# A change to a kernel

A Trainium2 kernel in raw Bass. Each change is traced through the code before it is run; then its result is given, and at the end why.

## The inputs

From the reference program:

~~~python
D_MODEL = 1024
BATCH = 1
SEQ = 256
DEPTH = 2
HEAD_DIM = 64
N_MIX_HEADS = D_MODEL // HEAD_DIM
CONV_WIDTH = D_MODEL // 4
CONV_GROUPS = CONV_WIDTH // HEAD_DIM
RET_HEADS = (N_MIX_HEADS - CONV_GROUPS) // 2
MOBA_HEADS = N_MIX_HEADS - CONV_GROUPS - RET_HEADS
RET_WIDTH = RET_HEADS * HEAD_DIM
MOBA_WIDTH = MOBA_HEADS * HEAD_DIM
IN_COLS = 4 * RET_WIDTH + 3 * MOBA_WIDTH + 3 * CONV_WIDTH
CONV_K = 3
RET_CHUNK = 128
MOBA_BLOCK = 256
MOBA_TOPK = 3
MOBA_Q_CHUNK = 16
REL_BUCKETS = 32
REL_MAX_DIST = 128
ROPE_BASE = 10000.0
D_FF = 256 * ((8 * D_MODEL // 3 + 255) // 256)
DN_ALPHA = (2.0 * DEPTH) ** 0.25
DN_BETA = (8.0 * DEPTH) ** -0.25
LN_EPS = 1e-5
F32 = jnp.float32
CTX_LEN = 256
GRID_W = 64
N_Q_HEADS = 8
N_KV_HEADS = 2
GQA_GROUP = N_Q_HEADS // N_KV_HEADS
Q_WIDTH = N_Q_HEADS * HEAD_DIM
KV_WIDTH = N_KV_HEADS * HEAD_DIM
CONV_WIDTH_2 = D_MODEL - Q_WIDTH
CONV_KERNEL = 31
IN_COLS_2 = Q_WIDTH + 2 * KV_WIDTH + 2 * CONV_WIDTH_2
Q_BLOCK = 128
def setup_inputs(seed=0):
    out = dict(first_inputs(seed))
    for name, value in second_inputs(seed + 1).items():
        if name != "x":
            out[name + "_2"] = value
    return out
def setup_inputs(seed=0):
    import zlib
    import numpy as np
    out = dict(_drawn_inputs(seed))
    spreads = {}
    factors = {'rel_bias': 3.522,
     'q_gain_2': 8.0,
     'k_gain_2': 8.0,
     'conv_b_2': 3.861,
     'ln_g_2': 4.602,
     'ln_b_2': 5.14,
     'beta_attn_2': 5.265,
     'beta_conv_2': 5.383,
     'final_g_2': 2.825}
    for name, (base, spread) in spreads.items():
        noise = np.random.default_rng([zlib.crc32(name.encode()), seed]).standard_normal(out[name].shape)
        drawn = base * np.exp(spread * noise) if base else spread * noise
        out[name] = __import__('jax').numpy.asarray(drawn.astype(out[name].dtype))
    for name, factor in factors.items():
        out[name] = (out[name] * factor).astype(out[name].dtype)
    return out
~~~

## The kernel

This version passes the check below. Parts that the changes do not touch are left out, as marked.

~~~python
from collections import namedtuple
from contextlib import ExitStack
import concourse.bass as bass
import numpy as np
from concourse import mybir
F32 = mybir.dt.float32
I32 = mybir.dt.int32
U32 = mybir.dt.uint32
ALU = mybir.AluOpType
ACT = mybir.ActivationFunctionType
AX = mybir.AxisListType.X
P = 128
D = 1024
S = 256
TT = S // P
DK = D // P
L = 2
# ... lines 18 to 29 left out
CW2, TAPS2 = 512, 31
HALO = TAPS2 // 2
# ... lines 32 to 34 left out
EH, EK, TOPK = 8, 128, 16
PICKS = EH * TOPK
WORDS = 6
N_EXP = EK * EK
LOW = -3.0e38
RING = 8
MORE_ROWS = 3
BESIDE = RING + TT + MORE_ROWS
DMA_SCRATCH = 4096
(SLOT_ROWS, SLOT_G, SLOT_PROJ, SLOT_KV, SLOT_MORE, SLOT_W0B, SLOT_W1B, SLOT_QKT, SLOT_PROBS, SLOT_W0A, SLOT_W1A,
 SLOT_W2A, SLOT_W2B, SLOT_W3A, SLOT_W3B) = range(15)
SLOT_FROM_TO = [(0, 72), (0, 180), (0, 256), (0, 180), (0, 256), (0, 256), (0, 256), (0, 256), (0, 180), (24, 256), (24, 256),
                (76, 256), (76, 256), (76, 256), (76, 256)]
SLOTS_OF_CHUNK = [(SLOT_W0A, SLOT_W0B), (SLOT_W1A,), (SLOT_W2A, SLOT_W2B), (SLOT_W3A, SLOT_W3B)]
Fetch = namedtuple("Fetch", ["slot", "turn", "follows"])
def ring_plan(n_rows):
    last, of_row, turns = [-1] * len(SLOT_FROM_TO), [], [0] * len(SLOT_FROM_TO)
    for n in range(n_rows):
        slot = min((i for i, (a, b) in enumerate(SLOT_FROM_TO) if a <= n < b), key=lambda i: (last[i], i))
        of_row.append(Fetch(slot, turns[slot], last[slot]))
        last[slot] = n
        turns[slot] += 1
    return of_row, turns, last
ROW_AT, TURNS_TAKEN, LAST_USE = ring_plan(256)
# ... lines 59 to 68 stand in the diff
            free = [g for g in range(groups) if done[g] < TAPS2]
# ... lines 70 to 78 stand in the diff
    return i if i < RING else 2 + (i - RING) % (RING - 2)
FRESH = len(SLOT_FROM_TO) - BESIDE
ROWS_LANDED = [len(range(i, L * 2 * PICKS - LEFT, BESIDE)) + sum(left_slot(j) == i for j in range(LEFT)) for i in range(BESIDE)]
FOUND = [(0, 0, 1), (0, 1, 2)] + [(t, 2 * q, 2 * q + 2) for t in range(TT) for q in range(4) if t + q]
UPS = 3
WS = 4
WCOL = 4096
MODS_N, MODP, MODW = 6, 4, D // 4
MOD_SETUP, MOD_BESIDE = 2, 6
FRONT, SECOND, LOWER, UPPER, TAIL = range(5)
MOD_HOME = [FRONT, SECOND, SECOND, UPPER, LOWER, LOWER, TAIL, LOWER, UPPER, TAIL, LOWER, UPPER]
PAIRED_ROWS = [(0, 4, TOPK), (4, TOPK, 4)]
PAIRED = sum((a1 - a0) * nb for a0, a1, nb in PAIRED_ROWS)
# ... lines 92 to 95 left out
PER_LAYER = ("inputs_loaded rows_loaded late_rows_loaded stored groups_done dve_step silu_ready gates_loaded stat_ready "
             "root_ready norm_ready xT_ready cols_ready proj_ready conv_in_ready rot_ready qkT_ready max_ready probs_ready "
             "probsT_ready ret_ready conv_ready conv_read pad_ready diag_ready act_in_ready act_out_ready merged_ready "
# ... lines 99 to 105 left out
    def mark(self, *name):
        self.n += 1
        self.at[name] = self.n
        return 1
    def of(self, *name):
        return self.at[name]
class Banks:
    def __init__(self, pe, banks):
        self.pe, self.banks, self.i, self.read_out = pe, banks, 0, {}
    def take(self, sem, value):
        b = self.banks[self.i % len(self.banks)]
        self.i += 1
        self.hold(b, sem, value)
        return b
    def in_turn(self):
        n = len(self.banks)
        return [self.banks[(self.i + j) % n] for j in range(n)]
    def leave_out(self, b):
        self.banks, self.i = [x for x in self.in_turn() if x != b], 0
    def put_back(self, b):
        self.banks, self.i = [b] + self.in_turn(), 0
    def hold(self, b, sem, value):
        if b in self.read_out:
            self.pe.wait_ge(*self.read_out[b])
        self.read_out[b] = (sem, value)
class Count:
# ... lines 132 to 140 left out
    def leave(self, rounds):
        assert self.n - self.start == self.per, (self.n - self.start, self.per)
        self.n = self.start + self.per * rounds
        self.per = 0
def program(nc, A, out):
    with ExitStack() as ctx:
# ... lines 147 to 154 left out
        row_landed = [sem(f"row_landed{i}") for i in range(BESIDE)]
# ... lines 156 to 169 left out
        left_used = sem("left_used")
        beside_used = sem("beside_used")
# ... lines 172 to 200 left out
        ROWS = sbuf("ROWS", [P, RING, D])
# ... lines 202 to 222 left out
        PS = ctx.enter_context(nc.psum_tensor("PS", [P, 8, 512], F32))
# ... lines 224 to 239 left out
        def transposes(pe, s, banks, groups, name, src, n_k, sem_, base, width=P):
# ... lines 241 to 272 left out
        def small_rows(sp, l):
            sp.dma_start(COLR[0:TAPS2, :], A["conv_w_2"][l]).then_inc(small_loaded, 16)
            for i, name in enumerate(("conv_b_2", "beta_attn_2", "beta_conv_2")):
                sp.dma_start(COLR[TAPS2 + i:TAPS2 + i + 1, :], A[name].rearrange("(o l) n -> l o n", o=1)[l]).then_inc(small_loaded, 16)
# ... lines 277 to 302 left out
        def beside_slot(l, n):
            i = (l * 2 * PICKS + n) % BESIDE
            return ROWS[:, i, :] if i < RING else ACC[:, i - RING, :] if i < RING + TT else MORE[:, i - RING - TT, :]
        def beside_in(engine, l, n):
            n += l * 2 * PICKS
            engine.wait_ge(row_landed[n % BESIDE], 16 * (n // BESIDE + 1))
        def left_in(engine, i):
            slot = left_slot(i)
            beside = (L * 2 * PICKS - LEFT - 1 - slot) // BESIDE + 1
            engine.wait_ge(row_landed[slot], 16 * (beside + (1 if i < RING else 2 + (i - RING) // (RING - 2))))
        def left_fetch(i):
            m = PICKS - LEFT + i
            nc.gpsimd.indirect_dma_start(
                ROWS[:, left_slot(i), :], None, one_by_one, bass.IndirectOffsetOnAxis(IDXV[L - 1][:, m:m + 1], 0),
            ).then_inc(row_landed[left_slot(i)], 16)
# ... lines 318 to 378 left out
        COLR = G[0:TAPS2 + 3, 2 * HD + P:2 * HD + P + CW2]
        LNR = G[:, 2 * HD + P + CW2:2 * HD + P + 3 * CW2].rearrange("p (i n) -> p i n", i=2)
        def stream_buffers(ph, latent):
# ... lines 382 to 398 left out
            B["COLC"] = sbuf("COLC", [P, CW2 // P, TAPS2 + 3], at=ph)
# ... lines 400 to 402 left out
            B["U"] = AR[:, 0:2048].rearrange("p (j s) -> p j s", j=8)
            B["PAD"] = AR[:, 2048:2048 + 4 * (S + 2 * HALO)].rearrange("p (j s) -> p j s", j=4)
# ... lines 405 to 414 left out
            if latent:
                B["EARLY"] = {SLOT_ROWS: AR[:, 2 * D:4 * D], SLOT_G: G[:, 0:2 * D], SLOT_PROJ: B["PROJ2"][:, 0:2 * D],
# ... lines 417 to 451 left out
        def stream_pe_in(pe, s, banks, groups, B, beside=None, first=0, turned=0):
# ... lines 453 to 464 left out
            def turn_queries():
                pe.wait_ge(s.rot_ready, 1)
# ... lines 467 to 481 left out
        def context_mixer_pe(pe, s, banks, groups, B, beside):
            n = TT * QH
            nk, nb = S, S // P
            banks.leave_out(5)
            banks.hold(5, s.conv_ready, 2)
            for i in range(n + 3):
# ... lines 488 to 495 left out
                for k in range(3 * i, min(3 * i + 3, TAPS2)):
                    pe.wait_ge(s.diag_ready, k + 1)
                    if k == 0:
                        pe.wait_ge(s.pad_ready, 1)
                    ins = nc.tensor.matmul(PS[:, 5, 0:S], diag(k), B["PAD"][:, 3, k:k + S], start=k == 0, stop=k == TAPS2 - 1)
                    if k == TAPS2 - 1:
                        ins.then_inc(s.groups_done, groups.mark("conv"))
                if i in MOD_STEPS:
                    beside(banks, 1 + MOD_STEPS.index(i))
                if i == CONV_STEP:
                    pe.wait_ge(s.conv_ready, 2)
                    banks.put_back(5)
                    for t in range(TT):
                        b = banks.take(s.conv_read, t + 1)
                        for j in range(CW2 // P):
                            ins = nc.tensor.transpose(PS[:, b, j * P:(j + 1) * P], B["U"][:, j, t * P:(t + 1) * P], ident)
# ... lines 512 to 550 left out
            pe.wait_ge(s.merged_ready, 1)
# ... lines 552 to 567 left out
        def peer_pe(pe, s, banks, groups, B, heads, first=0):
# ... lines 569 to 604 left out
                        if h == h1 - 1:
                            ins.then_inc(s.groups_done, groups.mark("ps", t, u, c))
                            groups.at["ps", t, u, c, "bank"] = bs[c]
            return turn_h, queries, scores
        def latent_mixer_pe(pe, s, banks, groups, B, first):
            nb = 2 * S // P
            turn_h, queries, key_scores = peer_pe(pe, s, banks, groups, B, HEADS2, first)
            def score(i):
                t, h = divmod(i, QH)
                q0 = HD * (h % 2)
                b = banks.take(s.probs_ready, i + 1)
                nc.tensor.matmul(PS[:, b, 0:2 * S], B["QT"][q0:q0 + HD, h // 2, t * P:(t + 1) * P],
# ... lines 617 to 630 stand in the diff
                for kb in range(nb):
                    ins = nc.tensor.transpose(PS[:, b, kb * P:(kb + 1) * P], B["PR"][:, j % 2, kb * P:(kb + 1) * P], ident)
                ins.then_inc(s.groups_done, groups.mark("pT", j))
                groups.at["pT", j, "bank"] = b
            def sum_values(j):
                t, h = divmod(j, QH)
                pe.wait_ge(s.probsT_ready, j + 1)
                kv = h // (QH // KVH)
                for kb in range(nb):
                    ins = nc.tensor.matmul(PS[:, 6 + t, h * HD:(h + 1) * HD], B["PT"][:, j % 2, kb * P:(kb + 1) * P],
                                           B["V"][:, kb, kv * HD:(kv + 1) * HD], start=(kb == 0), stop=(kb == nb - 1))
                ins.then_inc(s.groups_done, groups.mark("pv", j))
            def turn_conv(t):
                b = banks.take(s.conv_read, t + 1)
                for j in range(CW2 // P):
                    ins = nc.tensor.transpose(PS[:, b, j * P:(j + 1) * P], B["U"][:, j, t * P:(t + 1) * P], ident)
                ins.then_inc(s.groups_done, groups.mark("convT", t))
                groups.at["convT", t, "bank"] = b
# ... lines 649 to 655 left out
                k0 = {"O": 0, "Y": 4}[name]
                pe.wait_ge(s.catT_ready, CAT_ORDER.index((name, t)) + 1)
                if (name, t) == ("O", 0):
                    weights_in(pe, s, 4 + c, first)
                b = banks.take(sem, value)
                matmul_rows(pe, b, (0, 512), lambda k: CT[:, k0 + k, t * P:(t + 1) * P],
                            lambda k: wslot(c, DK, 512)[:, k0 + k, :], 4).then_inc(s.groups_done, groups.mark("product", name, t, c))
                groups.at["product", name, t, c, "bank"] = b
            def turn_keys(g):
                b = banks.take(s.keysT_ready, g + 1)
                for h in range(4):
                    o = (g * 4 + h) * P
# ... lines 668 to 675 stand in the diff
                    score(i + 1)
# ... lines 677 to 694 stand in the diff
            turn_branch("Y", 0)
            turn_keys(1)
            for c in range(2):
                product("Y", 0, c, s.mix_read, c + 1)
            pe.wait_ge(s.act_out_ready, 2)
# ... lines 700 to 707 stand in the diff
            for c in range(2):
                product("Y", 1, c, s.y_read, 2 + c + 1)
            queries(0, 1)
            key_scores(0, 1)
            score(QH)
            score(QH + 1)
            for i in range(QH + 2, TT * QH + 2, 2):
                if i < TT * QH:
                    score(i)
                    score(i + 1)
                for j in (i - 2, i - 1):
                    turn_probs(j)
# ... lines 720 to 722 left out
            def second_turn():
                pe.wait_ge(s.merged_ready, 3)
# ... lines 725 to 734 left out
        def stream_sp(sp, s, groups, B, l, who, beside=None, first=0, left=False, before=None):
# ... lines 736 to 749 left out
            else:
                before()
                gates()
                if left:
                    sp.wait_ge(left_used, LEFT)
                    sp.dma_start(cs_dram[L - 1], H[:, 0, :]).then_inc(s.stored, 16)
                for c in range(4, 8):
                    last = {4: ("proj", 0, 1), 5: ("proj", 1, 1), 6: ("u", 3), 7: ("u", 7)}[c]
                    sp.wait_ge(s.groups_done, groups.of(*last))
                    late_chunk(c)
            sp.wait_ge(s.rot_ready, 1)
# ... lines 761 to 763 left out
        def root(act, s, n, i, scale, e):
            act.wait_ge(s.stat_ready, i + 1)
            nc.scalar.activation(rt[:, i % 2, 0:n], st[:, i % 2, 0:n], ACT.Sqrt, bias=eps[:, e:e + 1],
                                 scale=scale).then_inc(s.root_ready, 1)
        def stream_act_turn(act, s, groups, B, t):
            act.wait_ge(s.cols_ready, 1)
            for j in range(2):
                act.wait_ge(s.groups_done, groups.of("xT", t, j))
                for k in range(4 * j, 4 * j + 4):
                    ins = nc.scalar.activation(XT[:, k, t * P:(t + 1) * P], PS[:, groups.at["xT", t, j, "bank"], k % 4 * P:(k % 4 + 1) * P],
                                               ACT.Identity, bias=B["MODC"][:, k:k + 1], scale=B["MODC"][:, 8 + k:9 + k])
# ... lines 775 to 783 left out
        def stream_act_in(act, s, groups, B, nk, beside=None, left=False, turned=0, rooted=0):
# ... lines 785 to 800 left out
            for i, j in enumerate(range(8) if beside else U_ORDER):
# ... lines 802 to 806 left out
                if left and j == 0:
                    act.wait_ge(left_used, 2)
                nc.scalar.activation(B["U"][:, j, :], PS[:, b, 0:S], ACT.Identity if j < 4 else ACT.Sigmoid
# ... lines 810 to 813 left out
        def context_mixer_act(act, s, groups, B, beside):
            bank = bank_for(act, s, groups)
            n, nk = TT * QH, S
            def columns_in(name, k0, beta):
                for j in range(2):
                    b = bank(name, j)
                    for k in range(2 * j, 2 * j + 2):
                        ins = nc.scalar.activation(CT[:, k0 + k, :], PS[:, b, (k % 2) * S:(k % 2 + 1) * S], ACT.Copy,
                                                   scale=B["COLC"][:, k, beta:beta + 1])
                    ins.then_inc(s.catT_ready, 1)
            for i in range(n + 2):
                if i - 1 in MOD_STEPS:
                    beside(1 + MOD_STEPS.index(i - 1))
                if i == CONV_STEP - 1:
                    act.wait_ge(s.groups_done, groups.of("conv"))
                    nc.scalar.activation(B["U"][:, 3, :], PS[:, 5, 0:S], ACT.Identity, bias=B["COLC"][:, 3, TAPS2:TAPS2 + 1]).then_inc(s.conv_ready, 1)
                if i == CONV_STEP + 1:
                    root(act, s, TT, 3, 1.0, 0)
                if i == n:
                    act.wait_ge(s.act_in_ready, 1)
                    nc.scalar.activation(B["Y"], B["Y"], ACT.Silu).then_inc(s.act_out_ready, 1)
                if i < n:
# ... lines 836 to 838 left out
                    nc.scalar.activation(B["PR"][:, i % 2, 0:nk], PS[:, groups.at["score", i, "bank"], 0:nk], ACT.Exp,
                                         bias=B["NMAX"][:, i:i + 1], accum_out=B["SUM"][:, 0, i:i + 1]
# ... lines 841 to 847 left out
            columns_in("yT", 4, TAPS2 + 2)
# ... lines 849 to 858 left out
            columns_in("oT", 0, TAPS2 + 1)
# ... lines 860 to 894 left out
        def latent_mixer_act(act, s, groups, B, left, first_softmax):
# ... lines 896 to 898 left out
            def exps(i):
# ... lines 900 to 902 left out
                nc.scalar.activation(B["PR"][:, i % 2, 0:nk], PS[:, groups.at["score", i, "bank"], 0:nk], ACT.Exp,
                                     bias=B["NMAX"][:, i:i + 1], accum_out=B["SUM"][:, 0, i:i + 1]
# ... lines 905 to 910 left out
            def silu(t):
                act.wait_ge(s.act_in_ready, t + 1)
                nc.scalar.activation(B["Y"][:, t, :], B["Y"][:, t, :], ACT.Silu).then_inc(s.act_out_ready, 1)
            def branch_turned(name, t):
                b = bank("catT", name, t)
                k0, beta = {"O": (0, TAPS2 + 1), "Y": (4, TAPS2 + 2)}[name]
                for k in range(4):
                    ins = nc.scalar.activation(CT[:, k0 + k, t * P:(t + 1) * P], PS[:, b, k * P:(k + 1) * P], ACT.Copy,
                                               scale=B["COLC"][:, k, beta:beta + 1])
                ins.then_inc(s.catT_ready, 1)
            def keys_turned(g):
                b = bank("keys", g)
                nc.scalar.copy(B["KPT"][:, 4 * g:4 * g + 4, :].rearrange("p h k -> p (h k)"), PS[:, b, :]
                               ).then_inc(s.keysT_ready, 1)
            for i in range(0, QH + 2, 2):
                if i:
                    probs_turned(i - 2)
                    probs_turned(i - 1)
# ... lines 929 to 936 stand in the diff
                silu(t)
            keys_turned(0)
            branch_turned("Y", 0)
            root(act, s, 2, 4, 1.0 / CW2, 1)
            keys_turned(1)
            act.wait_ge(s.y_scale_ready, 1)
            if left:
                act.wait_ge(s.stored, 16)
            for c in range(2):
                b = bank("product", "O", 0, c)
                nc.scalar.activation(H[:, 0, c * 512:(c + 1) * 512], PS[:, b, :], ACT.Copy, scale=ri[:, 0, 0:1]).then_inc(s.y_read, 1)
            branch_turned("Y", 1)
            root(act, s, 1, 5, 1.0 / D, 1)
# ... lines 950 to 952 left out
            for b in (2, 3):
                act.wait_ge(*groups.at["left", b])
# ... lines 955 to 969 left out
            def second_h():
                act.wait_ge(s.score_read, 2 * heads_up_to(HEADS2, TT - 1, EH))
                act.wait_ge(s.merged_ready, 3)
                copy_h(s, 1)
            def second_scores(u):
                if u == 0:
                    act.wait_ge(s.scaled_rows_used, LAST_USE[SLOT_ROWS] + 1)
                scores_in(1, u)
            return {4: lambda: root(act, s, 2, 6, 1.0 / CW2, 1), 7: lambda: queries_in(0, 2), 9: lambda: scores_in(0, 2),
                    11: lambda: branch_turned("O", 1), 26: lambda: queries_in(0, 3), 27: lambda: root(act, s, 1, 7, 1.0 / D, 1),
                    29: lambda: scores_in(0, 3), 35: lambda: h_turned(1), 40: lambda: queries_in(1, 0), 47: lambda: queries_in(0, 4),
                    50: lambda: scores_in(0, 4), 57: lambda: queries_in(1, 1), 65: lambda: queries_in(1, 2),
                    73: lambda: queries_in(1, 3), 82: lambda: second_scores(0), 85: lambda: second_scores(1),
                    88: lambda: second_scores(2), 91: lambda: second_scores(3), 100: second_h}
        def copy_h(s, t):
            nc.scalar.copy(h_of(t), H[:, t, :]).then_inc(s.h_copied, 1)
        def softmax_act(act, s, B, t, h0, h1, searched):
            act.wait_ge(s.act_in_ready, searched)
            e = B["EI"][:, 2 + t, h0 * TOPK:h1 * TOPK]
            nc.scalar.activation(e, e, ACT.Exp).then_inc(s.act_out_ready, 1)
# ... lines 990 to 1004 stand in the diff
                    pool.wait_ge(s.groups_done, groups.of(*{0: ("xT", TT - 1, 1), 16: ("u", 7)}[k]))
                nc.gpsimd.tensor_scalar(diag(k), ident, B["COLC"][:, 3, k:k + 1], None, ALU.mult).then_inc(s.diag_ready, 1)
        def norm_steps(dve, s, link):
            cur = {"stat": 0}
            def statistic(ins):
                ins.then_inc(s.stat_ready, 1)
                cur["stat"] += 1
            def inverse(i, n):
                dve.wait_ge(s.root_ready, i + 1)
                link(nc.vector.reciprocal(ri[:, i % 2, 0:n], rt[:, i % 2, 0:n]))
                return ri[:, i % 2]
            def inverse_root(n, ins):
# ... lines 1017 to 1033 left out
        def stream_dve_cols(dve, s, groups, B):
# ... lines 1035 to 1038 left out
            nc.vector.tensor_copy(B["COLC"][:].rearrange("p j n -> p (j n)"), PS[:, b, 0:136]).then_inc(s.cols_ready, 1)
# ... lines 1040 to 1044 left out
        def left_sums(dve, i0, i1):
            for i in range(i0, i1):
                m = PICKS - LEFT + i
                left_in(dve, i)
                dve.wait_ge(*((left_used, i) if i else (beside_used, L * 2 * PICKS - LEFT)))
                nc.vector.scalar_tensor_tensor(H[:, 0, :], ROWS[:, left_slot(i), :], COEF[:, 0, m:m + 1], H[:, 0, :], ALU.mult, ALU.add
                                               ).then_inc(left_used, 1)
        def stream_dve_in(dve, s, link, norms, groups, B, SRC, l, latent, stage, left=False, turned=0):
# ... lines 1053 to 1056 left out
            if left:
                left_sums(dve, LEFT_SECOND, LEFT)
            dve.wait_ge(gains_loaded, 16 * 4 * (stage + 1))
            link(nc.vector.tensor_scalar(GAIN[:, 0, :], GAIN[:, 0, :], HD ** -0.5, None, ALU.mult))
            nc.vector.memset(B["PAD"][:, :, 0:HALO], 0.0)
            link(nc.vector.memset(B["PAD"][:, :, HALO + S:S + 2 * HALO], 0.0))
# ... lines 1063 to 1103 left out
            dve.sem_inc(s.rot_ready, 1)
            if not latent:
                dve.wait_ge(s.conv_in_ready, 8)
                nc.vector.tensor_tensor(B["PAD"][:, :, HALO:HALO + S], B["U"][:, 0:4, :], B["U"][:, 4:8, :], ALU.mult).then_inc(s.pad_ready, 1)
                dve.wait_ge(s.pad_ready, 1)
        def taps_for(s, link, B):
            def tap_step(k):
                for j in range(3):
                    tap = B["COLC"][:, j, k:k + 1]
                    if k == 0:
                        ins = nc.vector.tensor_scalar(B["U"][:, j, :], B["PAD"][:, j, 0:S], tap, B["COLC"][:, j, TAPS2:TAPS2 + 1], ALU.mult, ALU.add)
                    else:
                        ins = nc.vector.scalar_tensor_tensor(B["U"][:, j, :], B["PAD"][:, j, k:k + S], tap, B["U"][:, j, :], ALU.mult, ALU.add)
                if k < TAPS2 - 1:
                    link(ins)
                else:
                    ins.then_inc(s.conv_ready, 1)
            return tap_step
        def conv_for(dve, s, link, B):
            step_of = {}
            def pad(g):
                dve.wait_ge(s.conv_in_ready, 2 * g + 2)
                nc.vector.tensor_tensor(B["PAD"][:, g, HALO:HALO + S], B["U"][:, g, :], B["U"][:, 4 + g, :], ALU.mult).then_inc(s.pad_ready, 1)
            def taps(part):
                for g, k in part:
                    tap = B["COLC"][:, g, k:k + 1]
                    if k == 0:
                        dve.wait_ge(s.pad_ready, g + 1)
                        ins = nc.vector.tensor_scalar(B["U"][:, g, :], B["PAD"][:, g, 0:S], tap, B["COLC"][:, g, TAPS2:TAPS2 + 1], ALU.mult, ALU.add)
                    else:
                        dve.wait_ge(s.dve_step, step_of[g])
                        ins = nc.vector.scalar_tensor_tensor(B["U"][:, g, :], B["PAD"][:, g, k:k + S], tap, B["U"][:, g, :], ALU.mult, ALU.add)
                    ins.then_inc(s.dve_step, 1)
                    step_of[g] = link.count.next()
            def taps_done():
                dve.wait_ge(s.dve_step, link.count.value())
                dve.sem_inc(s.conv_ready, 1)
            return pad, taps, taps_done
        def context_mixer_dve(dve, s, link, norms, groups, B, SRC):
# ... lines 1143 to 1145 left out
            def conv_norm(step):
# ... lines 1147 to 1157 left out
                else:
                    dve.wait_ge(s.conv_read, TT)
                    link(nc.vector.tensor_tensor(B["Y"], B["Y"], LNR[:, 0:1, :].to_broadcast([P, TT, CW2]), ALU.mult))
                    nc.vector.tensor_tensor(B["Y"], B["Y"], LNR[:, 1:2, :].to_broadcast([P, TT, CW2]), ALU.add).then_inc(s.act_in_ready, 1)
            for i in range(n):
# ... lines 1163 to 1165 left out
                for k in range(3 * i, min(3 * i + 3, TAPS2)):
# ... lines 1167 to 1182 left out
            ins.then_inc(s.merged_ready, 1)
            dve.wait_ge(s.merged_ready, 1)
# ... lines 1185 to 1187 left out
            for t in range(TT):
# ... lines 1189 to 1196 left out
                nc.vector.tensor_tensor(SRC[:, t, :], SRC[:, t, :], H[:, t, :], ALU.add).then_inc(s.merged_ready, 1)
                dve.wait_ge(s.merged_ready, 2 + t)
# ... lines 1199 to 1201 left out
        def latent_mixer_dve(dve, s, link, norms, groups, B, SRC):
            statistic, inverse, _, _ = norms
            pad, taps, taps_done = conv_for(dve, s, link, B)
# ... lines 1205 to 1212 left out
            def conv_norm(t, r):
# ... lines 1214 to 1217 left out
                nc.vector.tensor_tensor(B["Y"][:, t, :], B["Y"][:, t, :], LNR[:, 1, :], ALU.add).then_inc(s.act_in_ready, 1)
# ... lines 1219 to 1221 left out
            def merge_heads(t):
                dve.wait_ge(s.groups_done, groups.of("pv", t * QH + QH - 1))
                link(nc.vector.reciprocal(B["SUM"][:, 1, t * QH:(t + 1) * QH], B["SUM"][:, 0, t * QH:(t + 1) * QH]))
                nc.vector.tensor_tensor(B["O"][:, t, :].rearrange("p (h d) -> p h d", h=QH),
                                        PS[:, 6 + t, :].rearrange("p (h d) -> p h d", h=QH),
                                        B["SUM"][:, 1, t * QH:(t + 1) * QH].rearrange("p (h o) -> p h o", o=1).to_broadcast([P, QH, HD]), ALU.mult
                                        ).then_inc(s.merged_ready, 1)
                dve.wait_ge(s.merged_ready, 2 * t + 1)
# ... lines 1230 to 1233 left out
                nc.vector.scalar_tensor_tensor(H[:, t, cols], PS[:, groups.at["product", name, t, c, "bank"], :], scale,
                                               H[:, t, cols], ALU.mult, ALU.add).then_inc(s.mix_read, 1)
            def onto_x(t):
                nc.vector.tensor_tensor(SRC[:, t, :], SRC[:, t, :], H[:, t, :], ALU.add).then_inc(s.merged_ready, 1)
                dve.wait_ge(s.merged_ready, 2 * t + 2)
            def scaled_h(t, i):
                r = inverse(i, 1)
                link(nc.vector.scalar_tensor_tensor(H[:, t, :], SRC[:, t, :], r[:, 0:1], B["ROW"][2], ALU.mult, ALU.mult))
            def shifted_h(t):
                nc.vector.tensor_tensor(H[:, t, :], H[:, t, :], B["ROW"][1], ALU.add).then_inc(s.h_ready, 1)
            pad(0)
            pad(1)
# ... lines 1246 to 1259 stand in the diff
            r = inverse(3, TT)
            conv_norm(0, r)
            conv_norm(1, r)
            dve.wait_ge(s.act_out_ready, 1)
            statistic(squares(B["Y"][:, 0, :], 4, 1))
            dve.wait_ge(s.gates_loaded, 16 * 3)
            link(nc.vector.tensor_scalar(B["ROW"][2], B["ROW"][2], 1.0, None, ALU.add))
            r = inverse(4, 2)
            dve.sem_inc(s.y_scale_ready, 1)
            for c in range(2):
                add_product("Y", 0, c, r[:, 1:2])
            dve.wait_ge(s.mix_read, 2)
# ... lines 1272 to 1299 left out
        def search_for(dve, s, link, B, heads, latent, silus):
# ... lines 1301 to 1325 left out
            def packed(n, h0, h1, picks):
                tf, jf, ei, shift = B["TF"][:, 2 * h0:2 * h1, :], B["JF"][:, :, picks], B["EI"][:, 0:2, picks], B["J"][:, :, picks]
                word = B["TI"][:, 2 * h0:2 * h1, 0:WORDS].bitcast(F32)
                last = TOPK - 2 * WORDS
                link(nc.vector.scalar_tensor_tensor(word, tf[:, :, WORDS:2 * WORDS], 256.0, tf[:, :, 0:WORDS], ALU.mult, ALU.add))
                link(nc.vector.scalar_tensor_tensor(word[:, :, 0:last], tf[:, :, 2 * WORDS:TOPK], 65536.0, word[:, :, 0:last], ALU.mult, ALU.add))
# ... lines 1332 to 1354 left out
            def search_pairs(t, h0, h1):
# ... lines 1356 to 1403 left out
                nc.vector.tensor_tensor(ei, B["BV"][:, these], B["BV"][:, these, 0:1].to_broadcast([P, n, TOPK]), ALU.subtract
                                        ).then_inc(s.act_in_ready, 1)
            def softmax_tail(t, h0, h1, done):
                n, picks = h1 - h0, slice(h0 * TOPK, h1 * TOPK)
                dve.wait_ge(s.act_out_ready, silus + 1 + done)
# ... lines 1409 to 1415 left out
        with ExitStack() as ph:
# ... lines 1417 to 1449 left out
            def bias_pe(pe, banks):
                s, groups = layers[0], of_setup
                pe.wait_ge(s.late_rows_loaded, 12 * 16)
                for h in range(MOBA_H):
                    b = banks.take(s.score_read, h + 1)
                    nc.tensor.matmul(PS[:, b, 0:NB], flip, HANK[h], start=True, stop=True).then_inc(s.groups_done, groups.mark("bias", h))
                    groups.at["bias", h, "bank"] = b
# ... lines 1457 to 1461 left out
            def bias_act(act):
                s, groups = layers[0], of_setup
                for h in range(MOBA_H):
                    act.wait_ge(s.groups_done, groups.of("bias", h))
                    nc.scalar.copy(HANK[h], PS[:, groups.at["bias", h, "bank"], 0:NB]).then_inc(s.score_read, 1)
# ... lines 1467 to 1526 left out
            def context_dve_cols(dve):
# ... lines 1528 to 1533 left out
                nc.vector.tensor_copy(BC["COLC"][:].rearrange("p j n -> p (j n)"), PS[:, groups.at["cols", "bank"], 0:136]).then_inc(s.cols_ready, 1)
# ... lines 1535 to 1549 left out
            def context_sp(sp):
# ... lines 1551 to 1574 left out
                sp.wait_ge(s.merged_ready, 1 + TT)
# ... lines 1576 to 1649 left out
            def context_pool(pool):
                s, groups = layers[1], of_context
                pool.wait_ge(consts_loaded, 16)
                stream_pool(pool, s, groups, BC)
        with ExitStack() as ph:
# ... lines 1655 to 1662 left out
            SUM = sbuf("SUM1", [P, 2, 2 * MOBA_H], at=ph)
# ... lines 1664 to 1692 left out
            NPC = len(PROJ_CH)
# ... lines 1694 to 1700 left out
            def first_pe(pe):
                for l in range(L):
# ... lines 1703 to 1748 left out
                    pe.wait_ge(s.rot_ready, 1)
# ... lines 1750 to 1769 left out
                    for i in range(MOBA_H + 2):
                        if i < MOBA_H:
                            q0, pair = HD * (i % 2), i // 2
                            b = banks.take(s.act_in_ready, i + 1)
# ... lines 1774 to 1797 left out
                    pe.wait_ge(s.merged_ready, 1)
                    transposes(pe, s, banks, groups, "yT", lambda t, k: YR[:, t, k * P:(k + 1) * P], 3, s.catT_ready, 0)
                    pe.wait_ge(s.merged_ready, 2)
                    transposes(pe, s, banks, groups, "oT", lambda t, k: YM[:, t, k * P:(k + 1) * P], 3, s.catT_ready, 2)
                    pe.wait_ge(s.catT_ready, 4)
                    pe.wait_ge(s.conv_ready, 1)
# ... lines 1804 to 1812 left out
                    for t in range(TT):
# ... lines 1814 to 1821 left out
                        if t == 1:
                            pe.wait_ge(beside_used, 2 * PICKS * l + EARLY + TURNED + (RET_H + MOBA_H) * PER_HEAD + LATE)
# ... lines 1824 to 1838 left out
                    def down(i, r, last=False):
                        pe.wait_ge(down_loaded[r], 16 * (downs_before(l, r) + i // 2 + 1))
                        pe.wait_ge(s.hidden_ready, i + 1)
                        for t in range(TT):
                            for n in range(2):
                                for j in range(2):
                                    ins = nc.tensor.matmul(PS[:, 4 + 2 * t + n, :], HG[r][:, j, t * P:(t + 1) * P],
                                                           wslot(2 + r, 2, D)[:, j, n * 512:(n + 1) * 512], start=False,
                                                           stop=last and j == 1, skip_group_check=True)
                            if last and t == 0:
# ... lines 1849 to 1854 left out
                    down(PAIRS - 1, (PAIRS - 1) % 2, last=True)
            def first_sp(sp):
                for l in range(L):
# ... lines 1858 to 1868 left out
                    last = [("proj", c, 1) for c in range(NPC)]
# ... lines 1870 to 1872 left out
                    for c in range(4, 10):
                        sp.wait_ge(s.groups_done, groups.of(*last[c - 4]))
# ... lines 1875 to 1893 left out
                    if l == L - 1:
                        sp.wait_ge(s.act_in_ready, MOBA_H)
# ... lines 1896 to 1916 left out
                    if l == 0:
                        sp.wait_ge(beside_used, 2 * PICKS)
                        sp.dma_start(cs_dram[l], PROD[:]).then_inc(s.stored, 16)
            def first_act(act):
# ... lines 1921 to 1932 left out
                for l in range(L):
# ... lines 1934 to 1952 left out
                    act.wait_ge(s.rot_ready, 1)
# ... lines 1954 to 1961 left out
                    for i in range(MOBA_H):
                        act.wait_ge(s.max_ready, i + 1)
                        nc.scalar.activation(PR[:, i % 2, 0:P], PR[:, i % 2, 0:P], ACT.Exp, bias=NM[:, 2 * i:2 * i + 1],
                                             accum_out=SUM[:, 0, i:i + 1])
                        nc.scalar.activation(PR[:, i % 2, P:3 * P], PR[:, i % 2, P:3 * P], ACT.Exp, bias=NM[:, 2 * i + 1:2 * i + 2],
# ... lines 1967 to 1985 left out
                    for i in range(PAIRS):
                        if i == len(DOTS) - 1:
                            act.wait_ge(beside_used, 2 * PICKS * l + PICKS)
# ... lines 1989 to 1997 left out
            def first_dve(dve):
# ... lines 1999 to 2001 left out
                for l in range(L):
# ... lines 2003 to 2009 left out
                    def dots(n, h):
                        for m in range(taken["dots"], taken["dots"] + n):
                            beside_in(dve, l, m)
                            nc.vector.tensor_tensor_reduce(beside_slot(l, m), beside_slot(l, m), h, 1.0, 0.0, ALU.mult, ALU.add,
                                                           DOT[:, 0, m:m + 1]).then_inc(beside_used, 1)
                        taken["dots"] += n
                    def sums(n):
                        for m in range(taken["sums"], taken["sums"] + n):
                            slot, coef, total = beside_slot(l, PICKS + m), COEF[:, 0, m:m + 1], H[:, 0, :] if l else PROD[:]
                            beside_in(dve, l, PICKS + m)
                            if m == 0:
                                nc.vector.tensor_scalar(total, slot, coef, None, ALU.mult).then_inc(beside_used, 1)
                            else:
                                dve.wait_ge(beside_used, 2 * PICKS * l + PICKS + m)
                                nc.vector.scalar_tensor_tensor(total, slot, coef, total, ALU.mult, ALU.add).then_inc(beside_used, 1)
# ... lines 2025 to 2038 left out
                    ins.then_inc(s.rot_ready, 1)
                    dots(TURNED, in_psum)
                    dve.wait_ge(s.conv_in_ready, 6)
                    dve.wait_ge(s.rot_ready, 1)
# ... lines 2043 to 2052 left out
                    nc.vector.tensor_tensor(CT[:, 6:8, :], CT[:, 6:8, :], CONV[:, 0:2, :], ALU.mult).then_inc(s.conv_ready, 1)
# ... lines 2054 to 2075 left out
                    def scores(i):
# ... lines 2077 to 2081 left out
                        ins.then_inc(s.act_in_ready, 1)
                        dve.wait_ge(s.act_in_ready, i + 1)
# ... lines 2084 to 2091 left out
                    nc.vector.tensor_tensor(YR, YR, PROJ[:, :, RG:RG + RW], ALU.mult).then_inc(s.merged_ready, 1)
# ... lines 2093 to 2102 left out
                    nc.vector.tensor_tensor(YM.rearrange("p t (h d) -> p t h d", h=MOBA_H),
                                            PS[:, 4:6, 0:MW].rearrange("p t (h d) -> p t h d", h=MOBA_H),
                                            spread(SUM[:, 1, :]), ALU.mult).then_inc(s.merged_ready, 1)
# ... lines 2106 to 2165 left out
                    for t in range(TT):
                        if t:
                            sums(PICKS - (LEFT if l else 0) - taken["sums"])
# ... lines 2169 to 2177 left out
            def first_pool(pool):
                for l in range(L):
                    fetches = 2 * PICKS - (LEFT if l else 0)
                    for n in range(fetches):
# ... lines 2182 to 2187 left out
                        if l == 0 and n == RING:
# ... lines 2189 to 2194 left out
                        if l * 2 * PICKS + n >= BESIDE:
                            pool.wait_ge(beside_used, l * 2 * PICKS + n - BESIDE + 1)
# ... lines 2197 to 2199 left out
                        ).then_inc(row_landed[(l * 2 * PICKS + n) % BESIDE], 16)
# ... lines 2201 to 2222 left out
        def keys_pe_turn(pe, s, banks, groups):
            pe.wait_ge(s.rot_ready, 2)
            transposes(pe, s, banks, groups, "kT", lambda t, k: KD[:, t, k].rearrange("p c d -> p (c d)"), KVH, s.qkT_ready, 3)
        def keys_sp(sp, s, B):
            sp.wait_ge(s.picks_ready, TT * EH)
            sp.wait_ge(s.scaled_rows_used, max(LAST_USE[i] for i in (SLOT_ROWS, SLOT_G, SLOT_PROBS)) + 1)
# ... lines 2229 to 2235 left out
        def keys_act_rows(act, s, groups, B):
            act.wait_ge(s.cols_ready, 2)
            for j in range(DK // 2):
                act.wait_ge(s.groups_done, groups.of("kxT", j))
                for k in range(2):
                    ins = nc.scalar.activation(XT[:, 2 * j + k, :], PS[:, groups.at["kxT", j, "bank"], k * S:(k + 1) * S], ACT.Identity,
                                               bias=B["MODC"][:, 2 * j + k:2 * j + k + 1], scale=B["MODC"][:, 8 + 2 * j + k:9 + 2 * j + k])
# ... lines 2243 to 2250 left out
        def keys_dve(dve, s, link, groups, B, statistic, inverse, step):
# ... lines 2252 to 2276 left out
            else:
# ... lines 2278 to 2281 left out
                ins.then_inc(s.rot_ready, 1)
# ... lines 2283 to 2292 left out
        with ExitStack() as ph:
# ... lines 2294 to 2297 left out
            def latent_pe(pe):
                for l in range(L):
                    s, groups = layers[l], of_layer[l]
                    if l == 0:
                        pe.wait_ge(cleared, 3)
                        banks = Banks(pe, [0, 1, 2, 3, 4, 5])
                        for b in (4, 5):
                            banks.hold(b, layers[1].down_read, TT + 1)
                        stream_pe_cols(pe, s, banks, groups, 1)
                    else:
                        banks = ahead
                        banks.banks, banks.i = banks.in_turn() + [0, 1], 0
                    stream_pe_in(pe, s, banks, groups, B, first=L + 2 + l, turned=l)
                    later = latent_mixer_pe(pe, s, banks, groups, B, L + 2 + l)
                    for b in (4, 5):
                        banks.hold(b, s.sums_added, 1)
                    for n in range(TT * PICKS):
                        if n in later:
                            later[n]()
                        if n == PICKS:
                            for b in (0, 1):
                                banks.hold(b, s.sums_added, 2)
                            for b in (2, 3):
                                banks.read_out[b] = (s.rows_used, PICKS)
# ... lines 2322 to 2330 left out
                        if l + 1 < L and n == NEXT_COLS:
                            ahead = Banks(pe, [2, 3, 4, 5])
                            ahead.read_out = dict(banks.read_out)
# ... lines 2334 to 2345 left out
            def latent_sp(sp):
                for l in range(L):
                    s, groups = layers[l], of_layer[l]
                    def before():
                        if l == 0:
                            sp.wait_ge(beside_used, L * 2 * PICKS - LEFT)
# ... lines 2352 to 2354 left out
                    stream_sp(sp, s, groups, B, l, 0, first=1, left=l == 0, before=before)
# ... lines 2356 to 2359 left out
                    if l + 1 < L:
                        sp.wait_ge(s.rot_ready, 2)
# ... lines 2362 to 2374 left out
            def latent_act(act):
                for l in range(L):
                    s, groups = layers[l], of_layer[l]
                    stream_act_in(act, s, groups, B, 2 * S, left=l == 0, turned=1)
# ... lines 2379 to 2429 left out
            def latent_dve(dve):
# ... lines 2431 to 2435 left out
                for l in range(L):
                    s, groups, link = layers[l], of_layer[l], links[l]
                    statistic, inverse = norms[l][0:2]
                    stream_dve_in(dve, s, link, norms[l], groups, B, X, l, True, 1 + l, left=l == 0, turned=TT - l)
# ... lines 2440 to 2476 left out
                        if l + 1 < L and n == NEXT_STAT:
                            dve.wait_ge(cleared, 4)
                            stream_dve_stat(dve, norms[l + 1], X, 0)
                        if l + 1 < L and n == NEXT_NORM:
                            stream_dve_norm(dve, layers[l + 1], norms[l + 1], B, X, 0)
                        if l + 1 < L and n == NEXT_READ:
                            stream_dve_cols(dve, layers[l + 1], of_layer[l + 1], B)
                    onto_stream(1)
                    if l + 1 < L:
                        nc.vector.tensor_scalar(BASE[:], BASE[:], float(N_EXP), None, ALU.add)
                stream_dve_stat(dve, norms[L - 1], X, 1)
                final(1)
# ... lines 2489 to 2496 stand in the diff
                            SLOT_W0A: [(s.groups_done, groups.of("product", "O", 1, 0))], SLOT_W1A: [(s.groups_done, groups.of("product", "O", 1, 1))],
                            **{i: [(s.groups_done, groups.of("pq", 1, 1))] for i in (SLOT_W2A, SLOT_W2B)},
                            **{i: [(s.groups_done, groups.of("pq", 1, 3))] for i in (SLOT_W3A, SLOT_W3B)},
                            SLOT_MORE: [(layers[0].sums_added, TT)] if l else [(beside_used, L * 2 * PICKS - LEFT)]}
                    for n in range(TT * PICKS):
                        t, m = divmod(n, PICKS)
                        if l == 0 and n == PICKS:
                            clear_layer(pool, 1)
                        if m % TOPK == 0:
                            pool.wait_ge(s.picks_ready, n // TOPK + 1)
                        fetch = ROW_AT[n]
                        if fetch.follows >= 0:
                            pool.wait_ge(s.scaled_rows_used, fetch.follows + 1)
                        else:
                            for which, count in free[fetch.slot]:
# ... lines 2512 to 2611 left out
~~~

## The check

Each version is built for the chip and then run in the instruction-level simulator with its race detector on. The run must end, and the outputs must be finite and agree with the reference within bounds. A version can fail by a data race, a semaphore race, a deadlock, NaN or inf, wrong values, a read of memory that it has not written, or a refusal by the build. The simulator fills memory that was never written with NaN and refuses most reads of bytes that still belong to an earlier tile.

## Change 1, to the kernel above

~~~diff
--- before.py
+++ after.py
@@ -59,10 +59,9 @@
 NSCALE = 4
 U_ORDER = (0, 4, 1, 5, 2, 6, 3, 7)
 QK_TURN = 6
-PE_GROUP = 3
-PE_TAPS = (0, 6, 12, 18, 24, TAPS2)
+VECTOR_GROUPS = 4
 def tap_plan(parts):
-    done, before, plan = [0] * PE_GROUP, None, []
+    done, before, plan = [0] * VECTOR_GROUPS, None, []
     for n, groups in parts:
         plan.append([])
         for _ in range(n):
@@ -70,9 +69,9 @@
             g = min(free, key=lambda g: (g == before, done[g], g))
             plan[-1].append((g, done[g]))
             done[g], before = done[g] + 1, g
-    assert done == [TAPS2] * PE_GROUP, done
+    assert done == [TAPS2] * VECTOR_GROUPS, done
     return plan
-TAP_PLAN = tap_plan([(12, 2), (14, 3), (14, 3), (14, 3), (14, 3), (25, 3)])
+TAP_PLAN = tap_plan([(12, 2), (16, 3), (12, 4), (12, 4), (12, 4), (60, 4)])
 LEFT = 26
 LEFT_FIRST, LEFT_SECOND = 5, 8
 def left_slot(i):
@@ -617,14 +616,6 @@
                                  B["KT"][q0:q0 + HD, h // (QH // KVH), 0:2 * S], start=True, stop=True
                                  ).then_inc(s.groups_done, groups.mark("score", i))
                 groups.at["score", i, "bank"] = b
-            def taps(ks):
-                for k in ks:
-                    pe.wait_ge(s.diag_ready, k + 1)
-                    if k == 0:
-                        pe.wait_ge(s.pad_ready, PE_GROUP + 1)
-                    ins = nc.tensor.matmul(PS[:, 5, 0:S], diag(k), B["PAD"][:, PE_GROUP, k:k + S], start=k == 0, stop=k == TAPS2 - 1)
-                    if k == TAPS2 - 1:
-                        ins.then_inc(s.groups_done, groups.mark("conv"))
             def turn_probs(j):
                 pe.wait_ge(s.probs_ready, j + 1)
                 b = banks.take(s.probsT_ready, j + 1)
@@ -668,8 +659,6 @@
                     ins = nc.tensor.transpose(PS[:, b, h * P:(h + 1) * P], B["KEYS"][:, o:o + P], ident)
                 ins.then_inc(s.groups_done, groups.mark("keys", g))
                 groups.at["keys", g, "bank"] = b
-            banks.leave_out(5)
-            banks.hold(5, s.conv_ready, 2)
             for i in range(0, QH + 2, 2):
                 if i < QH:
                     score(i)
@@ -677,18 +666,17 @@
                 if i:
                     turn_probs(i - 2)
                     turn_probs(i - 1)
-                taps(range(PE_TAPS[i // 2], PE_TAPS[i // 2 + 1]))
                 if i:
                     sum_values(i - 2)
                     sum_values(i - 1)
-            pe.wait_ge(s.conv_ready, 2)
-            banks.put_back(5)
-            for t in range(TT):
-                turn_conv(t)
             pe.wait_ge(s.merged_ready, 1)
+            banks.banks, banks.i = banks.in_turn() + [6], 0
             turn_branch("O", 0)
             for c in range(2):
                 product("O", 0, c, s.y_read, c + 1)
+            pe.wait_ge(s.conv_ready, 1)
+            for t in range(TT):
+                turn_conv(t)
             pe.wait_ge(s.late_rows_loaded, 16 * 2)
             turn_keys(0)
             pe.wait_ge(s.act_out_ready, 1)
@@ -700,8 +688,7 @@
             turn_branch("Y", 1)
             for b in (2, 3):
                 groups.at["left", b] = banks.read_out[b]
-            banks.read_out[6] = (s.merged_ready, 1)
-            banks.banks, banks.i = [b for b in banks.in_turn() if b not in (2, 3)] + [6], 0
+            banks.banks, banks.i = [b for b in banks.in_turn() if b not in (2, 3)], 0
             turn_h(0)
             queries(0, 0)
             key_scores(0, 0)
@@ -929,8 +916,6 @@
                 if i < QH:
                     exps(i)
                     exps(i + 1)
-            act.wait_ge(s.groups_done, groups.of("conv"))
-            nc.scalar.activation(B["U"][:, 3, :], PS[:, 5, 0:S], ACT.Identity, bias=B["COLC"][:, 3, TAPS2:TAPS2 + 1]).then_inc(s.conv_ready, 1)
             branch_turned("O", 0)
             root(act, s, TT, 3, 1.0, 0)
             for t in range(TT):
@@ -990,15 +975,15 @@
         def diag(k):
             side = (CT if k < 16 else XT)[:].rearrange("p k s -> p (k s)")
             return side[:, (k % 16) * P:(k % 16 + 1) * P]
-        def stream_pool(pool, s, groups, B, left=False):
-            if left:
-                for i in range(LEFT):
-                    if i >= RING:
-                        pool.wait_ge(left_used, i - RING + 3)
-                    else:
-                        last = L * 2 * PICKS - LEFT - 1
-                        pool.wait_ge(beside_used, last - (last - left_slot(i)) % BESIDE + 1)
-                    left_fetch(i)
+        def left_rows_pool(pool):
+            for i in range(LEFT):
+                if i >= RING:
+                    pool.wait_ge(left_used, i - RING + 3)
+                else:
+                    last = L * 2 * PICKS - LEFT - 1
+                    pool.wait_ge(beside_used, last - (last - left_slot(i)) % BESIDE + 1)
+                left_fetch(i)
+        def stream_pool(pool, s, groups, B):
             pool.wait_ge(s.cols_ready, 1)
             for k in range(TAPS2):
                 if k in (0, 16):
@@ -1246,14 +1231,15 @@
             taps(TAP_PLAN[0])
             pad(2)
             taps(TAP_PLAN[1])
-            pad(PE_GROUP)
+            pad(3)
             for i in range(0, QH, 2):
                 maximum(i)
                 maximum(i + 1)
-                taps(TAP_PLAN[2 + i // 2])
-            taps_done()
+                taps(TAP_PLAN[2 + i // 2][0:12])
             merge_heads(0)
             link(squares(B["O"][:, 0, :], 4, 0))
+            taps(TAP_PLAN[5][12:])
+            taps_done()
             for t in range(TT):
                 conv_stat(t)
             statistic(nc.vector.tensor_copy(st[:, 1, 0:TT], B["BN"][:, :, 7]))
@@ -2489,8 +2475,9 @@
             def latent_pool(pool):
                 for l in range(L):
                     s, groups = layers[l], of_layer[l]
-                    stream_pool(pool, s, groups, B, left=l == 0)
-                    free = {SLOT_ROWS: [(s.conv_ready, 2)], SLOT_G: [(s.rot_ready, 1), (s.act_in_ready, TT)],
+                    if l == 0:
+                        left_rows_pool(pool)
+                    free = {SLOT_ROWS: [(s.conv_ready, 1)], SLOT_G: [(s.rot_ready, 1), (s.act_in_ready, TT)],
                             SLOT_PROJ: [(s.rot_ready, 1), (s.groups_done, groups.of("keys", 1))], SLOT_KV: [(s.rot_ready, 1)],
                             SLOT_QKT: [(s.groups_done, groups.of("score", TT * QH - 1))], SLOT_PROBS: [(s.groups_done, groups.of("pv", TT * QH - 1))],
                             SLOT_W0B: [(s.groups_done, groups.of("product", "Y", 1, 0))], SLOT_W1B: [(s.groups_done, groups.of("product", "Y", 1, 1))],
~~~

### Trace

1. The hunks, in diff order.
   - Constants: `VECTOR_GROUPS = 4` and a new `TAP_PLAN`.
   - `latent_mixer_pe`: `taps` is removed, with the `leave_out(5)`/`put_back(5)` pair. Bank 6 joins the rotation after `merged_ready` 1. `turn_conv` moves behind the O products and waits `conv_ready` 1. The later list drops only banks 2 and 3.
   - `latent_mixer_act`: the bias activation into `U[:, 3, :]` and its wait go.
   - Pool: `left_rows_pool` is split out and the latent `diag` writes go.
   - DVE: four tap groups, with 48 taps after `merge_heads(0)`.
   - `free`: SLOT_ROWS waits `conv_ready` 1.

2. Does the tap plan build? The parts sum to 12+16+12+12+12+60 = 124 = 4·31, and `free` excludes full groups, so every group ends at 31 and the assert holds. The first part gives groups 0 and 1 six taps each. In the loop, i = 0, 2, 4, 6 selects plans 2, 3, 4, 5. Plans 2 to 4 hold exactly 12 taps, and `[0:12]` with `[12:]` covers the 60 once. No tap is lost or repeated.

3. Is group 3 legal and ready on DVE? `pad(3)` waits `conv_in_ready` 8, reads `U[:,3]` and `U[:,7]`, and makes the fourth `pad_ready` increment. Tap (3,0) appears first in plan 2, after `pad(3)`, and executes `dve.wait_ge(s.pad_ready, g + 1)`, that is 4. So it overwrites `U[:,3]` only after the product has been read out. The bias enters through `COLC[:, g, TAPS2:TAPS2 + 1]`, as the activation had it. Later taps wait `step_of[g]`, which supplies the completion wait that a same-engine read-after-write needs under the Trainium skill's VectorE page.

4. `conv_ready` now has one increment: `taps_done` waits `link.count.value()` and then does `sem_inc`. All 124 taps carry `then_inc(s.dve_step, 1)`, so the value 1 means all four groups have landed. The PE wait and the SLOT_ROWS wait both ask for 1. The context mixer keeps its own two increments and waits of 2 on `layers[1]`. A printed latent wait for 2 no longer exists.

5. What did the removed waits carry? ACT's wait for "conv" guarded bank 5 and kept `branch_turned("O", 0)` from overwriting diag tiles in CT. No latent diag tile is written now. Older PE reads of CT precede the O transposes on PE, and matmuls complete in program order by the TensorE page, so `bank("catT", "O", 0)` covers them. On Pool, the waits on `cols_ready`, "xT" and "u" go with the loop. The first fetch still waits `picks_ready` 1 and its slot's list, and left-row fetching keeps its waits and its place.

6. Can O or the square scratch overlap PAD, which now stays live beyond `merge_heads(0)`? Their homes are left out. SLOT_ROWS is `AR[:, 2 * D:4 * D]`, columns 2048 to 4095, and PAD occupies 2048 to 3191 of it. That slot takes row 0 with only `conv_ready` in its list, while "O" of t=1 is turned late enough that ACT handles it at n=11. An O inside PAD would already be destroyed by a fetched row. The t=1 squares feed `root(act, s, 2, 6, ...)` at n=4, so scratch in PAD would likewise spoil rows. For U: the old PE `turn_conv` ran after pv 7 with no order against `merge_heads(0)` or its squares, so an overlap with U would have been a race in the passing kernel. The overlap question closes.

7. Bank 5 in the score loop: `take` waits on the stored entry. The loop now rotates six banks, which only loosens it. Its pv sums stay in bank 6.

8. Bank 6: `pe.wait_ge(s.merged_ready, 1)` precedes the new list, and that increment is on the instruction reading `PS[:, 6 + t, :]`. In layer 0 `read_out` has no entry for 6. In layer 1 the copied dictionary may hold a layer-0 pair, and the printed `clear_layer(pool, 1)` clears the other layer, so that wait is met once layer 0 has finished its reads. Bank 6 is not already in either list (`[0..5]`, or `[2..5] + [0, 1]`), so it is not doubled.

9. Deadlock through the seven-bank rotation? Positions: p0 branch O0, p1 and p2 products O0, p3 and p4 convT, p5 keys 0, p6 branch Y0. Then p0 keys 1, p1 and p2 products Y0, p3 branch Y1.
   - Keys 1 waits for ACT's `catT_ready` on O0, which ACT reaches early.
   - Product Y0 c=0 waits `y_read` 1. ACT makes it after `keys_turned(1)` and `y_scale_ready`. Keys 1 is already issued, and `y_scale_ready` needs root 4, which ACT runs before keys 1.
   - Product c=1 waits `y_read` 2, which needs no Y product.
   - Branch Y1 waits `conv_read` 1, already satisfied for conv_norm.
   No cycle appears.

10. The conv chain: PE turns O0 and issues its products without conv. DVE runs 48 taps meanwhile, then increments `conv_ready`. PE turns both halves, and `conv_stat` feeds root 3. ACT reaches root 3 after `branch_turned("O", 0)`, which needs only `merged_ready` 1. The statistic order stays 3, 4 and so on, and the O squares still precede both.

11. `groups.at["left", b]`: whatever the rotation, banks 2 and 3 hold entries among steps listed in 9. Those owned by ACT are signalled before its left wait. `conv_read` and `mix_read` come from DVE without needing ACT's later work. Removing 2 and 3 leaves 0, 1, 4, 5, 6, the same set as earlier; oldest-first order keeps each first take behind an already releasable reader.

12. Names: `stream_pool` is called by the context without `left`; `groups.of("conv")` survives only in context code among printed lines. Marks are renumbered by `mark`, so no fixed count breaks. Some latent DVE, SP and PE lines are left out and are not guessed at.

13. The riskiest new access is DVE tapping group 3 while heads are merged, followed by PE's `U` reads. `pad_ready` 4, the `dve_step` chain and `pe.wait_ge(s.conv_ready, 1)` close it. The bank 6 move is closed by `merged_ready` 1. No printed line yields a fault, so the forecast is a pass.

Verdict before the run: it passes the check (chance of passing: 84 in 100).

### Result

The version passed the check. It also gave the right result on a Trainium2 chip.

## Why change 1 passed

A near version deadlocked:

~~~text
DeadlockException: Deadlock detected!
simulate(): machine quiescent with 14 timeline(s) still parked — deadlock:
  Core 0: PE waits for ACT, ACT waits for PE.
  Core 0: PE is stuck at I-3349 (Matmult, kernel.py:659): y_read_0 (Sem180) is 0 and must be >= 1. ACT I-7674 (Activation, kernel.py:932) would add 1, but comes 2 instructions after I-7670, where ACT is stuck; 3 more instructions would add to it.
  Core 0: ACT is stuck at I-7670 (TensorCopy, kernel.py:910): groups_done_0 (Sem153) is 51 and must be >= 52. PE I-3352 (Matmult, kernel.py:659) would add 1, but comes 3 instructions after I-3349, where PE is stuck; 71 more instructions would add to it.
[cut]
~~~

From that version to this one:

~~~diff
--- before.py
+++ after.py
@@ -671,4 +671,5 @@
                     sum_values(i - 1)
             pe.wait_ge(s.merged_ready, 1)
+            banks.banks, banks.i = banks.in_turn() + [6], 0
             turn_branch("O", 0)
             for c in range(2):
@@ -688,6 +689,5 @@
             for b in (2, 3):
                 groups.at["left", b] = banks.read_out[b]
-            banks.read_out[6] = (s.merged_ready, 1)
-            banks.banks, banks.i = [b for b in banks.in_turn() if b not in (2, 3)] + [6], 0
+            banks.banks, banks.i = [b for b in banks.in_turn() if b not in (2, 3)], 0
             turn_h(0)
             queries(0, 0)
~~~

The riskiest place is bank rotation after the move of `turn_conv`. Seven takes come before `turn_keys(1)`: branch O0, two O0 products, two conv turns, keys 0 and branch Y0. With six banks, keys 1 is the eighth take and lands on the second bank taken, which holds `(s.y_read, 1)` from the first O0 product. ACT makes that increment only after `keys_turned(1)` in program order, and `keys_turned(1)` waits for the keys 1 transposes: a cycle.

The near version's message shows it. A PE matmult waits for `y_read_0` at 1. ACT I-7670, a TensorCopy, waits for `groups_done_0` at 52, which PE I-3352, three instructions after I-3349, would add. The message does not name the functions, but by the line numbers of the printed diffs kernel.py:659 is the transpose in `turn_keys` and kernel.py:910 is the copy in `keys_turned`. The wait for `y_read` marks the call as the one for keys 1, and I-3349 to I-3352 are its four transposes.

Here `banks.banks, banks.i = banks.in_turn() + [6], 0` makes seven banks before branch O0. Branch Y0 takes bank 6, and keys 1 takes the bank of branch O0, whose reader signals `catT_ready` much earlier. `pe.wait_ge(s.merged_ready, 1)` orders bank 6 after its pv sums are read. The rule, that a take waits for the bank's last reader, comes from the code's `hold`.

The trace in hindsight. The forecast was right. Step 9 decided it: it counted seven positions, put keys 1 on p0 and the Y0 products on p1 and p2, which wait for `y_read` 1 and 2 after keys 1 is issued. It did not test six banks, but its positions give the cycle at once. Step 6 inferred the homes of O and the square scratch from the behaviour of other uses, since their lines are left out; the simulator pass found no race there, and the chip run gave the right result. Step 12 left unprinted lines open, and the runs showed no fault from them.

To carry over. When a step that takes PSUM banks is moved ahead of others in a rotating list, recount which earlier reader each later take waits for, and check that this reader does not itself wait, in its engine's program order, for that take.
